# A change to a kernel

A Trainium2 kernel in raw Bass. Each change is traced through the code before it is run; then its result is given, and at the end why.

## The inputs

From the reference program:

~~~python
D_MODEL = 1024
BATCH = 1
SEQ = 256
DEPTH = 2
N_EVEN = (DEPTH + 1) // 2
N_ODD = DEPTH // 2
GLA_HEADS = 4
GLA_DK = 64
GLA_DV = 128
GLA_GATE_RANK = 16
GLA_GATE_TAU = 16.0
GLA_CHUNK = 64
DSA_HEADS = 4
DSA_HEAD_DIM = 128
IDX_HEADS = 8
IDX_DIM = 64
DSA_TOPK = 256
POOL_WINDOWS = (2, 4, 8, 16)
POOL_GROUPS = 4
POOL_CH = 128
SB_HEADS = 4
SB_HEAD_DIM = 128
BLOCK_Q = 128
ROPE_THETA = 10000.0
NORM_EPS = 1e-6
D_FF = ((8 * D_MODEL + 3 * 256 - 1) // (3 * 256)) * 256
AB_SPLITS = (GLA_HEADS * GLA_DK, GLA_HEADS * GLA_DK, GLA_HEADS * GLA_DV, GLA_GATE_RANK,
             GLA_HEADS * GLA_DV,
             DSA_HEADS * DSA_HEAD_DIM, DSA_HEADS * DSA_HEAD_DIM, DSA_HEADS * DSA_HEAD_DIM,
             IDX_HEADS * IDX_DIM, IDX_DIM, IDX_HEADS)
AB_IN = sum(AB_SPLITS)
D_MIX_AB = GLA_HEADS * GLA_DV + DSA_HEADS * DSA_HEAD_DIM
CD_SPLITS = (POOL_GROUPS * POOL_CH, SB_HEADS * SB_HEAD_DIM, SB_HEADS * SB_HEAD_DIM,
             SB_HEADS * SB_HEAD_DIM)
def setup_inputs(seed=0):
    out = dict(first_inputs(seed))
    for name, value in second_inputs(seed + 1).items():
        if name != "x":
            out[name + "_2"] = value
    return out
def setup_inputs(seed=0):
    import zlib
    import numpy as np
    out = dict(_drawn_inputs(seed))
    spreads = {}
    factors = {'gla_gate_b': 8.0,
     'dsa_q_norm': 5.413,
     'dsa_k_norm': 6.76,
     'sb_q_norm': 5.036,
     'sb_k_norm': 4.875,
     'lambda_q1_2': 6.035,
     'lambda_k1_2': 5.227,
     'lambda_q2_2': 2.91,
     'attn_subln_g_2': 4.968,
     'ffn_norm_g_2': 4.506,
     'final_norm_g_2': 2.716}
    for name, (base, spread) in spreads.items():
        noise = np.random.default_rng([zlib.crc32(name.encode()), seed]).standard_normal(out[name].shape)
        drawn = base * np.exp(spread * noise) if base else spread * noise
        out[name] = __import__('jax').numpy.asarray(drawn.astype(out[name].dtype))
    for name, factor in factors.items():
        out[name] = (out[name] * factor).astype(out[name].dtype)
    return out
~~~

## The kernel

This version passes the check below. Parts that the changes do not touch are left out, as marked.

~~~python
import math
import concourse.bass as bass
from concourse import mybir
from concourse.alu_op_type import AluOpType as ALU
F32 = mybir.dt.float32
F32R = mybir.dt.float32r
I32 = mybir.dt.int32
ACT = mybir.ActivationFunctionType
AX = mybir.AxisListType.X
T = 256
M = 16
L = T + M
D = 1024
KC = D // 128
# ... lines 15 to 21 left out
E_N = 16
CAP = 2 * L // E_N
# ... lines 24 to 28 left out
GATHERS = [(0, 2, 4), (2, 5, 4), (5, 10, 2), (10, E_N, 2)]
GATHER_AT = {(1, 2): (1, 0), (1, 3): (1, 1)}
# ... lines 31 to 33 left out
TILES = ((0, 128), (128, 128), (256, 16))
# ... lines 35 to 45 left out
def offsets(table):
    at, out = 0, {}
# ... lines 48 to 57 left out
NARROW, SMALL = 40 + 128, 16
# ... lines 59 to 85 left out
SPLIT_AT = {x: n for n, x in enumerate(SPLIT_UNITS)}
NSPLIT = 6
RMS = ["mix0", "dq0", "dq1", "go0", "go1", "dk0", "dk1", "ffn0", "mix1", "sq0", "sq1", "sk0", "sk1", "ffn1", "mix2"]
RMS += ["sl0", "sl1", "sl2", "sl3", "ffn2"]
RMS_AT = {x: n for n, x in enumerate(RMS)}
# ... lines 91 to 97 stand in the diff
        if i < 11:
            out += [("up", i, j, u) for j in range(2) for u in range(2)]
        if i:
            out += [("dn", i - 1, j, 0) for j in range(2)]
# ... lines 102 to 108 left out
        self.t, self.full, self.n, self.taken, self.before, self.done = t, full, n, taken, before, done
    def v(self, *shape):
        a = self.t[:, 0:math.prod(shape)]
        if len(shape) == 1:
            return a
        if len(shape) == 2:
            return a.rearrange("p (a b) -> p a b", b=shape[1])
        return a.rearrange("p (a b c) -> p a b c", b=shape[1], c=shape[2])
# ... lines 117 to 119 left out
        self.full = [nc.alloc_semaphore(f"full{i}") for i in range(NBANK)]
        self.taken = [nc.alloc_semaphore(f"taken{i}") for i in range(NBANK)]
        self.n_full, self.n_taken = [0] * NBANK, [0] * NBANK
        self.turn, self.held, self.uses = 0, {}, {}
    def take(self, key, takers=1, hold=False):
        while self.turn % NBANK in self.held.values():
            self.turn += 1
        i = self.turn % NBANK
        self.turn += 1
        before = self.n_taken[i]
        self.n_full[i] += 1
        self.n_taken[i] += takers
        if hold:
            self.held[key] = i
        assert key not in self.uses, key
        self.uses[key] = Use(self.t[i], self.full[i], self.n_full[i], self.taken[i], before, self.n_taken[i])
        return self.uses[key]
# ... lines 137 to 143 left out
    def v(self, a, b):
        return self.t[:, 0:a * b].rearrange("p (a b) -> p a b", b=b)
# ... lines 146 to 162 left out
        self.t, self.at = t, 0
    def take(self, *shape, at=None):
        n = math.prod(shape)
        o = self.at if at is None else at
        if at is None:
            self.at += n
        a = self.t[:, o:o + n]
        if len(shape) == 1:
            return a
        names = "abcd"[:len(shape)]
        spec = f"p ({' '.join(names)}) -> p {' '.join(names)}"
        return a.rearrange(spec, **{c: s for c, s in zip(names[1:], shape[1:])})
def flat(a):
    return a.rearrange("p a b -> p (a b)")
def bc(ap, *shape):
    return ap.to_broadcast([128, *shape])
SEMS = [
    "first_used", "vecs", "cols_in", "cond_in", "ones_in", "consts", "x", "pos", "narrow", "small", "gup", "later", "poolw", "ex0", "ex1", "ex2", "ex3", "ex4", "last0", "last1", "last2", "last3", "last4", "last5", "lastu0", "lastu1", "out",
    "czeros", "cols", "cond", "ada", "mod", "xr", "sa", "square", "squares", "ln", "rs", "hs", "hn",
    "angle", "trig", "g1one", "iwt", "gate_a", "gate_d", "decay_a", "decay_d", "cosm", "rope", "qeke", "kdqd", "atzero", "at", "relu", "score",
    "topk", "state", "ot", "nsq", "norm", "logit", "soft", "softmax", "silu_g", "mix",
# ... lines 184 to 190 stand in the diff
        sbt = nc.alloc_sbuf_tensor
        self.A, self.out = A, out
        self.sem = {n: nc.alloc_semaphore(n) for n in SEMS}
        with nc.sbuf_tensor("TAIL", [128, TAIL + SLOT], F32) as t:
# ... lines 195 to 207 left out
        self.HWC = sbt("HWC", [128, n], F32)
        self.H = self.HWC[:, 0:KC * L].rearrange("p (k t) -> p k t", k=KC)
        self.HX = self.H[:, :, M:L]
        self.WS = self.HWC[:, KC * L:KC * (L + SMALL)].rearrange("p (k t) -> p k t", k=KC)
        self.CL = self.HWC[:, KC * (L + SMALL):KC * (L + SMALL) + LN]
        self.X = sbt("X", [128, KC, L], F32)
# ... lines 214 to 234 left out
        self.diff.HL = self.HWCR[:, 0:KC * L].rearrange("p (k t) -> p k t", k=KC)
# ... lines 236 to 240 left out
        self.first = {x: Slot(t, self.sem[f"ex{i}"], 16, None) for i, (x, t) in enumerate(zip(keys, places))}
        for x, p, i in zip(BESIDE, keys[3:5], (3, 4)):
            self.first[x] = Slot(places[i], self.sem[f"ex{i}"], 32, self.first[p])
    def cc(self, name, a=0, b=None):
        if name in LOFF:
            o, n = LOFF[name]
            return self.CL[:, o:o + n]
        o, n = COFF[name]
        return self.C[:, o + a:o + (n if b is None else b)]
    def vv(self, name, a=0, b=None):
        o, n = VOFF[name]
        return self.VC[:, o + a:o + (n if b is None else b)]
# ... lines 253 to 286 left out
        self.mx, self.sm = [s.take(4), s.take(4)], [s.take(4), s.take(4)]
# ... lines 288 to 317 left out
class DiffViews:
    def __init__(self, t, r, s):
# ... lines 320 to 322 left out
        self.mx, self.sm = [t.take(3, 2) for _ in range(4)], [t.take(3, 2) for _ in range(4)]
# ... lines 324 to 330 left out
        assert t.at <= 2600 and s.at <= 21440 - 2600 - 4096 - KC * L, (t.at, s.at)
class ExpertViews:
    def __init__(self, s):
        self.LG = s.take(L)
        self.AFF, self.MSK, self.SV = s.take(3, 16), s.take(3, 16), s.take(3, 16)
        self.mx, self.sm = s.take(3), s.take(3)
# ... lines 337 to 343 stand in the diff
        self.OG, self.OGT, self.Y = s.take(3, E_N * 64), s.take(8, L), s.take(2, D)
        assert s.at <= o, s.at
        s.at = o
        self.XF = s.take(2, D, at=s.at)
        self.FT = s.take(3, D)
        self.XG = [s.take(KC, (GATHERS[0][1] - GATHERS[0][0]) * CAP)]
        s.at = 14336
# ... lines 351 to 358 stand in the diff
def pe_bank(nc, k, key, takers=1, hold=False):
    u = k.banks.take(key, takers, hold)
    if u.before:
        nc.tensor.wait_ge(u.taken, u.before)
    return u
def pe_busy(nc, k, u, n, cols=256):
    for _ in range(n):
        nc.tensor.matmul(u.t[:, 0:cols], k.cc("ones"), k.C[:, 0:cols], start=True, stop=True)
def pe_chunk(nc, k, key, wap, j, h, n, hn=None, busy=0):
    u = pe_bank(nc, k, key)
    pe_busy(nc, k, u, busy)
    for c in range(KC):
        if hn is not None:
            nc.tensor.wait_ge(k.sem["hn"], hn + c + 1)
        ins = nc.tensor.matmul(u.t[:, 0:n], wap[:, c, j * 128:(j + 1) * 128], h[:, c, :], start=c == 0, stop=c == KC - 1)
# ... lines 374 to 378 left out
        ins = nc.tensor.matmul(u.t[0:m, :], h[:, c, r:r + m], wap[:, c, :], start=c == 0, stop=c == KC - 1)
    ins.then_inc(u.full, 1)
    return u
class PeStat:
    def __init__(self, nc, k, name, c0):
        self.nc, self.k, self.name, self.c0, self.n, self.u = nc, k, name, c0, 0, None
    def upto(self, n):
# ... lines 386 to 388 left out
        while self.n < n:
            c = self.n
            nc.tensor.wait_ge(k.sem["square"], SQ[self.name] + c + 1)
            ins = nc.tensor.matmul(self.u.t[:, 0:L - c0], k.cc("ones"), k.H[:, c, c0:L], start=c == 0, stop=c == KC - 1)
# ... lines 393 to 396 left out
def pe_norm(nc, k, name, squares, sem, n):
# ... lines 398 to 400 left out
    nc.tensor.matmul(u.t[:, 0:m], k.cc("ones"), squares, start=True, stop=True).then_inc(u.full, 1)
# ... lines 402 to 404 left out
def pe_out_stat(nc, k, name, c0):
    u = pe_bank(nc, k, ("rms", name))
    nc.tensor.wait_ge(k.sem["squares"], 6 * OUT_STATS.index(name) + 6)
    nc.tensor.matmul(u.t[:, 0:L - c0], k.cc("ones"), k.H[:, 0, c0:L], start=True, stop=False)
    nc.tensor.wait_ge(k.sem["square"], SQ[name] + KC)
    nc.tensor.matmul(u.t[:, 0:L - c0], k.cc("ones"), k.H[:, KC - 1, c0:L], start=False, stop=True).then_inc(u.full, 1)
# ... lines 411 to 417 left out
def pe_ab(nc, k):
    pe, s, v, P, ring = nc.tensor, k.sem, k.ab, k.banks, k.ring
    ones = k.cc("ones")
# ... lines 421 to 472 left out
        ins = pe.matmul(u.t[:, 256 * i:256 * i + 256], v.G1[0:17, i * 128:(i + 1) * 128], k.GUP[:, :], start=True, stop=True)
# ... lines 474 to 486 left out
        ins = pe.transpose(u.v(2, 8)[:, i, :], v.IWR[0:8, i * 128:(i + 1) * 128], k.cc("ident")[0:8, 0:8])
# ... lines 488 to 607 left out
        per = 512 // nk
# ... lines 609 to 615 left out
    for i in (1, 0):
        LG = v.LG1 if i else v.LG0
# ... lines 618 to 656 left out
    pe, s, v, P = nc.tensor, k.sem, k.ffn[layer], k.banks
# ... lines 658 to 734 left out
def pe_cd(nc, k):
    pe, s, v, P, ring = nc.tensor, k.sem, k.cd, k.banks, k.ring
    def chunk(name, j, hn=None):
# ... lines 738 to 764 left out
    after = k.cc("after")
# ... lines 766 to 773 left out
    for hd in range(4):
# ... lines 775 to 780 left out
        pe.matmul(u.t[:, 128:T], v.V[:, 1, hd * 128:(hd + 1) * 128], v.LB[:, hd, 256:384], start=False, stop=True,
                  skip_group_check=True).then_inc(u.full, 1)
# ... lines 783 to 792 left out
def pe_diff(nc, k):
    pe, s, v, P, ring = nc.tensor, k.sem, k.diff, k.banks, k.ring
# ... lines 795 to 868 left out
        P0 = v.PB[hd % 2][0]
# ... lines 870 to 920 left out
    for j in range(1, 4):
        chunk("cb", j)
    pe.wait_ge(s["onorm"], 4)
    for j in range(4):
# ... lines 925 to 961 stand in the diff
    pe.wait_ge(s["rtop"], 10)
    for i, (r, m) in enumerate(TILES):
        ins = pe.transpose(u.v(3, 16)[0:m, i, :], v.WK[0:16, 6 + r:6 + r + m], ident[0:16, 0:16])
    ins.then_inc(u.full, 1)
    u = pe_bank(nc, k, "rank")
    pe_busy(nc, k, u, 1)
    t = P["picked"]
    pe.wait_ge(t.taken, t.done)
    for i, (r, m) in enumerate(TILES):
        for j in range(i + 1):
            km = TILES[j][1]
            lt = k.cc("before")[0:km, 0:m] if j == i else ones[0:km, 0:m]
            ins = pe.matmul(u.v(3, 16)[0:m, i, :], lt, v.MSK[0:km, j, :], start=j == 0, stop=j == i)
    ins.then_inc(u.full, 1)
    for i in range(3):
# ... lines 977 to 1008 stand in the diff
    def back_map(g):
        u = pe_bank(nc, k, ("back", g))
        for i, (r, m) in enumerate(TILES):
            pe.wait_ge(s["og"], i + 1)
            ins = pe.transpose(u.t[0:NP, r:r + m], v.OG[0:m, i, g * 128:g * 128 + NP], ident[0:m, 0:m])
        ins.then_inc(u.full, 1)
    def gate_up(e, i):
# ... lines 1016 to 1018 left out
        pieces = (e, i) == (E_N - 1, 3)
        if not pieces:
            pe.wait_ge(wu.sem, wu.n)
# ... lines 1022 to 1029 stand in the diff
            pe.matmul(u.t[0:CAP, :], xs, wg.v(KC, 512)[:, c, :], start=c == 0, stop=c == KC - 1)
            ins = pe.matmul(u.t[64:64 + CAP, :], xs, wu.v(KC, 512)[:, c, :], start=c == 0, stop=c == KC - 1)
            if e == 0 and i < 2 and c in (1, 3, 5):
                ins.then_inc(s["first_used"], 1)
# ... lines 1034 to 1042 left out
    def down(e, i, u):
# ... lines 1044 to 1056 left out
        if i < 3:
            ins.then_inc(s["edown"], 1)
# ... lines 1059 to 1068 left out
    def turn_residual(i):
        t = P["comb", 6, KC - 1]
        pe.wait_ge(t.taken, t.done)
        for half in range(2):
            u = pe_bank(nc, k, ("fin", i, half), hold=True)
            for c in range(4):
                pe.matmul(u.t[:, c * 128:(c + 1) * 128], k.X[:, 4 * half + c, M + 128 * i:M + 128 * i + 128], ident,
                          start=c == 0, stop=False, skip_group_check=True)
    def combine_last():
        t = P["eo", E_N - 1]
        pe.wait_ge(t.taken, t.done)
        pe.wait_ge(P["back", 7].taken, P["back", 7].done)
        for i in range(2):
            for half in range(2):
# ... lines 1083 to 1091 stand in the diff
        if e and e % 2 == 0:
            combine(e // 2 - 1)
        for i in range(1, 4):
# ... lines 1095 to 1100 stand in the diff
        u = pe_bank(nc, k, ("eo", e), takers=2, hold=True)
        down(e, 0, u)
        turn_hidden(e, 3)
        for i in range(1, 4):
# ... lines 1105 to 1117 left out
def act_out(nc, u, dst, src, f=ACT.Copy, **kw):
    nc.scalar.wait_ge(u.full, u.n)
    nc.scalar.activation(dst, src, f, **kw).then_inc(u.taken, 1)
def act_rms(nc, k, name, ps, n, a):
    i, s, u = RMS_AT[name], k.sem, k.banks["rms", name]
    nc.scalar.wait_ge(u.full, u.n)
    nc.scalar.activation(a, ps, ACT.Ln, bias=k.cc("eps"), scale=1.0 / n).then_inc(s["ln"], 1)
    nc.scalar.wait_ge(s["ln"], 2 * i + 1)
    nc.scalar.activation(a, a, ACT.Exp, scale=-0.5).then_inc(s["ln"], 1)
def act_stat(nc, k, name, c0):
    act_rms(nc, k, name, k.banks["rms", name].t[:, 0:L - c0], D, k.RS[:, 2, 0:L - c0])
def act_head(nc, k, name, m):
    act_rms(nc, k, name, k.banks["rms", name].t[:, :], 128, m[:, 3, :])
def act_square(nc, k, c0, c, u=None, n=None):
    if u is not None:
        nc.scalar.wait_ge(u.taken, u.done if n is None else n)
    nc.scalar.activation(k.H[:, c, c0:L], k.X[:, c, c0:L], ACT.Square).then_inc(k.sem["square"], 1)
def act_shift(nc, k, name, layer):
    nc.scalar.wait_ge(k.sem["sa"], sa_done(layer, 0))
    for c in range(KC):
        nc.scalar.wait_ge(k.sem["hs"], HS[name] + c + 1)
        h = k.H[:, c, M:L]
        nc.scalar.activation(h, h, ACT.Identity, bias=k.shift(layer, 0)[:, c:c + 1]).then_inc(k.sem["hn"], 1)
def act_ab(nc, k, high):
    act, s, v, P = nc.scalar, k.sem, k.ab, k.banks
# ... lines 1143 to 1151 left out
    for c in range(KC):
# ... lines 1153 to 1158 left out
        act.activation(h, h, ACT.Identity, bias=k.shift(0, 0)[:, c:c + 1], scale=k.SA[:, 0, c:c + 1]).then_inc(s["hn"], 1)
# ... lines 1160 to 1167 left out
    act.activation(v.GT, v.GT, ACT.Exp, scale=-1.0).then_inc(s["gate_a"], 1)
    act.wait_ge(s["gate_a"], 1)
    act.activation(v.GT, v.GT, ACT.Ln, bias=k.cc("one")).then_inc(s["gate_a"], 1)
# ... lines 1171 to 1179 left out
    def chunk(name, j, dst, scale=1.0):
# ... lines 1181 to 1188 left out
    act.activation(v.E2, v.E1, ACT.Exp, scale=-1.0).then_inc(s["decay_a"], 1)
# ... lines 1190 to 1218 left out
    def square(buf, src):
# ... lines 1220 to 1252 left out
    for n, i in enumerate((1, 0)):
        LG = v.LG1 if i else v.LG0
# ... lines 1255 to 1306 left out
    act, s, v, P = nc.scalar, k.sem, k.ffn[layer], k.banks
# ... lines 1308 to 1342 left out
def act_cd(nc, k, high):
    act, s, v, P = nc.scalar, k.sem, k.cd, k.banks
# ... lines 1345 to 1348 left out
    def square(buf, src):
# ... lines 1350 to 1393 left out
def act_diff(nc, k, split):
    act, s, v, P = nc.scalar, k.sem, k.diff, k.banks
    act_out(nc, P["lam"], v.LM[:, 2:4], P["lam"].t[:, 0:2], ACT.Exp)
    act_stat(nc, k, "mix2", 0)
    for c in range(KC):
        act.wait_ge(s["hn"], HN["mix2"] + c + 1)
        act.activation(v.HH[:, c, :], k.H[:, c, :], ACT.Copy).then_inc(s["dhh"], 1)
# ... lines 1401 to 1468 left out
    pv(3)
    subln(3)
    for c in range(KC):
# ... lines 1472 to 1494 stand in the diff
        if 4 * e + i >= 2:
            t = P["egu", e, i - 2] if i >= 2 else P["egu", e - 1, i + 2]
# ... lines 1497 to 1514 stand in the diff
        act.wait_ge(u.full, u.n)
        if e == 0:
            act.wait_ge(s["yzero"], 1)
        if g >= 2:
            t = P["comb", g - 2, KC - 1]
            act.wait_ge(t.full, t.n)
        act.activation(v.Y[r:r + CAP, g % 2, 0:512], u.t[0:CAP, :], ACT.Copy).then_inc(u.taken, 1)
    def squares(i, half):
        u, n = P["fin", i, half], 2 * i + half
        act.wait_ge(u.full, u.n)
        act.activation(k.HWC[:, 512 * n:512 * n + 512], u.t[:, :], ACT.Square, accum_out=v.ss[:, i, half:half + 1]).then_inc(u.taken, 1)
    def root(i):
        a = v.fr[:, i, 1:2]
        act.wait_ge(s["fin_rs"], 5 * i + 1)
        act.activation(a, v.fr[:, i, 0:1], ACT.Ln, bias=k.cc("eps"), scale=1.0 / D).then_inc(s["fin_root"], 1)
        act.wait_ge(s["fin_root"], 2 * i + 1)
        act.activation(a, a, ACT.Exp, scale=-0.5).then_inc(s["fin_root"], 1)
    def final(i):
        x = v.XF[:, i, 512:1024]
        act.wait_ge(s["weighed"], 2 * i + 2)
        act.wait_ge(s["fin_rs"], 5 * i + 5)
        act.activation(x, x, ACT.Identity, scale=v.fr[:, i, 3:4]).then_inc(s["final_a"], 1)
# ... lines 1537 to 1552 left out
def dve_rms_begin(nc, k, name, ps, n, r, v, a):
    i, s, u = RMS_AT[name], k.sem, k.banks["rms", name]
    nc.vector.wait_ge(s["ln"], 2 * i + 1)
    nc.vector.tensor_scalar(v, ps, 1.0 / n, EPS, ALU.mult, ALU.add).then_inc(u.taken, 1)
    nc.vector.wait_ge(s["ln"], 2 * i + 2)
    nc.vector.tensor_tensor(r, a, a, ALU.mult).then_inc(s["rs"], 1)
def dve_rms_end(nc, k, name, r, v, a):
    i, s, u = RMS_AT[name], k.sem, k.banks["rms", name]
    nc.vector.wait_ge(u.taken, u.done)
    nc.vector.wait_ge(s["rs"], 3 * i + 1)
    nc.vector.scalar_tensor_tensor(out=v, in0=v, scalar=-0.5, in1=r, op0=ALU.mult, op1=ALU.mult).then_inc(s["rs"], 1)
    nc.vector.wait_ge(s["rs"], 3 * i + 2)
    nc.vector.scalar_tensor_tensor(out=r, in0=v, scalar=1.5, in1=a, op0=ALU.add, op1=ALU.mult).then_inc(s["rs"], 1)
# ... lines 1566 to 1568 left out
def rms_done(name):
    return 3 * RMS_AT[name] + 3
def dve_stat(nc, k, name, c0):
    n = L - c0
    dve_rms(nc, k, name, k.banks["rms", name].t[:, 0:n], D, k.RS[:, 0, 0:n], k.RS[:, 1, 0:n], k.RS[:, 2, 0:n])
def dve_heads(nc, k, name, bufs, src, weight):
# ... lines 1575 to 1577 left out
    def end(z):
        m, n, x = bufs[z], f"{name}{z}", src[:, 512 * z:512 * z + 512]
        dve_rms_end(nc, k, n, m[:, 1, :], m[:, 2, :], m[:, 3, :])
        nc.vector.wait_ge(k.sem["rs"], rms_done(n))
# ... lines 1582 to 1621 left out
    nc.vector.wait_ge(k.sem["rs"], rms_done(name))
# ... lines 1623 to 1625 left out
def dve_normed(nc, k, name, c0, weight):
    nc.vector.wait_ge(k.sem["rs"], rms_done(name))
    for c in range(KC):
        nc.vector.scalar_tensor_tensor(out=k.H[:, c, c0:L], in0=k.X[:, c, c0:L], scalar=weight[:, c:c + 1], in1=k.RS[:, 0, 0:L - c0],
                                       op0=ALU.mult, op1=ALU.mult).then_inc(k.sem["hn"], 1)
# ... lines 1631 to 1637 left out
    s, done = k.sem, 6 * OUT_STATS.index(stat)
# ... lines 1639 to 1646 left out
            nc.vector.tensor_tensor(k.H[:, 0, c0:L], k.H[:, 0, c0:L], k.H[:, c - 1, c0:L], ALU.add).then_inc(s["squares"], 1)
def dve_ab(nc, k, low):
    dve, s, v, P = nc.vector, k.sem, k.ab, k.banks
# ... lines 1650 to 1688 left out
    for i in range(4):
        p = 2.0 ** (2 - 9 * (i + 1))
        part = math.floor(rest / p) * p if i < 3 else rest
# ... lines 1692 to 1740 left out
    at = [0]
# ... lines 1742 to 1802 left out
    for n, i in enumerate((1, 0)):
        LG, nk = (v.LG1 if i else v.LG0), 128 * (i + 1)
        dve.wait_ge(s["topk"], 18 if i else 36)
        per = 512 // nk
# ... lines 1807 to 1814 left out
        dve.tensor_reduce(v.mx[i], LG, AX, ALU.max, negate=True).then_inc(s["soft"], 1)
    for n, i in enumerate((1, 0)):
        LG = v.LG1 if i else v.LG0
# ... lines 1818 to 1858 left out
    dve, s, v, P = nc.vector, k.sem, k.ffn[layer], k.banks
# ... lines 1860 to 1911 left out
    dve, s, v, P = nc.vector, k.sem, k.cd, k.banks
# ... lines 1913 to 1959 left out
def dve_diff(nc, k, split):
    dve, s, v, P = nc.vector, k.sem, k.diff, k.banks
# ... lines 1962 to 1983 left out
    def attend(hd):
        mx, sm = v.mx[hd], v.sm[hd]
        P0, P1 = v.PB[hd % 2]
# ... lines 1987 to 2007 left out
    def subln(hd):
# ... lines 2009 to 2011 left out
        dve.tensor_scalar(o, o, k.vv("subln"), 1.0 - LAM0, ALU.mult, ALU.mult).then_inc(s["osub"], 1)
        dve.wait_ge(s["osub"], hd + 1)
        dve.wait_ge(s["rs"], rms_done(f"sl{hd}"))
# ... lines 2015 to 2023 left out
    def convolve(j):
# ... lines 2025 to 2027 left out
        for t in (1, 2):
            dve.wait_ge(s["conv"], 3 * j + t)
            dve.scalar_tensor_tensor(out=v.CX[:, j, :], in0=v.U[:, j, t:L + t], scalar=cv[:, t, j:j + 1], in1=v.CX[:, j, :],
                                     op0=ALU.mult, op1=ALU.add).then_inc(s["conv"], 1)
# ... lines 2032 to 2069 left out
    split.upto(24)
    convolve(2)
    convolve(3)
    convolved(0)
# ... lines 2074 to 2088 stand in the diff
        else:
            dve.wait_ge(u.taken, u.done)
        dve.reciprocal(v.sm[0:m, i:i + 1], v.sm[0:m, i:i + 1]).then_inc(s["raff"], 1)
        dve.wait_ge(s["raff"], 2 * i + 1)
        dve.tensor_scalar(v.AFF[0:m, i, :], v.AFF[0:m, i, :], v.sm[0:m, i:i + 1], None, ALU.mult).then_inc(s["raff"], 1)
    u = P["affinity"]
# ... lines 2095 to 2101 stand in the diff
        dve.max(v.m8[0:16, :], v.WK[0:16, :]).then_inc(s["rtop"], 1)
        dve.wait_ge(s["rtop"], 2 * n + 1)
        dve.match_replace(v.WK[0:16, :], v.m8[0:16, :], v.WK[0:16, :], -1.0).then_inc(s["rtop"], 1)
    u = P["picked"]
    dve.wait_ge(u.full, u.n)
    for i, (r, m) in enumerate(TILES):
        dve.tensor_scalar(v.MSK[0:m, i, :], u.v(3, 16)[0:m, i, :], 0.0, None, ALU.is_lt).then_inc(s["rmask"] if i < 2 else u.taken, 1)
# ... lines 2109 to 2120 stand in the diff
                                         op0=ALU.add, op1=ALU.mult).then_inc(s["rank"] if i < 2 else u.taken, 1)
                if i < 2:
                    dve.wait_ge(s["rank"], i + 1)
                else:
                    dve.wait_ge(u.taken, u.done)
            o = v.OH[0:m, i, a * CAP:b * CAP].rearrange("p (e s) -> p e s", s=CAP)
# ... lines 2127 to 2136 stand in the diff
        if n >= 2:
            t = P["eturn", e, i - 2] if i >= 2 else P["eturn", e - 1, i + 2]
            dve.wait_ge(t.full, t.n)
        dve.tensor_tensor(v.HT[0:CAP, i % 2, :], u.t[64:64 + CAP, :], v.SG[0:CAP, i % 2, :], ALU.mult).then_inc(u.taken, 1)
    def turned(e, i):
# ... lines 2142 to 2146 left out
        dve.tensor_copy(v.HD[e % 2][:, 4 * i:4 * i + 4, :], u.v(4, CAP)).then_inc(u.taken, 1)
    def combine(g):
        for c in range(KC):
            u = P["comb", g, c]
            dve.wait_ge(u.full, u.n)
            if c == 0:
                t = P["diff", "out", KC - 1] if g == 0 else P["comb", g - 1, KC - 1]
                dve.wait_ge(t.taken, t.done)
# ... lines 2155 to 2166 stand in the diff
        dve.wait_ge(u.full, u.n)
        if e == 0:
            dve.wait_ge(s["yzero"], 1)
        if g >= 2:
            t = P["comb", g - 2, KC - 1]
            dve.wait_ge(t.full, t.n)
        dve.tensor_copy(v.Y[r:r + CAP, g % 2, 512:1024], u.t[64:64 + CAP, :]).then_inc(u.taken, 1)
    def weighed(i, half):
        u = P["fin", i, half]
        dve.wait_ge(u.taken, u.done)
        dve.tensor_tensor(v.XF[:, i, half * 512:half * 512 + 512], u.t[:, :], k.CB[:, half * 512:half * 512 + 512], ALU.mult).then_inc(s["weighed"], 1)
    def sums(i):
        f, n = v.fr[:, i, :], 5 * i
        for half in range(2):
            u = P["fin", i, half]
            dve.wait_ge(u.taken, u.done)
        dve.tensor_tensor(f[:, 0:1], v.ss[:, i, 0:1], v.ss[:, i, 1:2], ALU.add).then_inc(s["fin_rs"], 1)
        dve.wait_ge(s["fin_rs"], n + 1)
        dve.tensor_scalar(f[:, 2:3], f[:, 0:1], 1.0 / D, EPS, ALU.mult, ALU.add).then_inc(s["fin_rs"], 1)
    def root(i):
        f, n = v.fr[:, i, :], 5 * i
        dve.wait_ge(s["fin_root"], 2 * i + 2)
        dve.tensor_tensor(f[:, 3:4], f[:, 1:2], f[:, 1:2], ALU.mult).then_inc(s["fin_rs"], 1)
        dve.wait_ge(s["fin_rs"], n + 3)
        dve.scalar_tensor_tensor(out=f[:, 2:3], in0=f[:, 2:3], scalar=-0.5, in1=f[:, 3:4], op0=ALU.mult, op1=ALU.mult).then_inc(s["fin_rs"], 1)
        dve.wait_ge(s["fin_rs"], n + 4)
        dve.scalar_tensor_tensor(out=f[:, 3:4], in0=f[:, 2:3], scalar=1.5, in1=f[:, 1:2], op0=ALU.add, op1=ALU.mult).then_inc(s["fin_rs"], 1)
    def final(i):
        x = v.XF[:, i, 0:512]
        dve.wait_ge(s["weighed"], 2 * i + 1)
        dve.wait_ge(s["fin_rs"], 5 * i + 5)
        dve.tensor_scalar(x, x, v.fr[:, i, 3:4], None, ALU.mult).then_inc(s["final_d"], 1)
    dve.wait_ge(s["fin_in"], 16)
# ... lines 2200 to 2220 left out
    pool, s, v, P = nc.gpsimd, k.sem, k.ab, k.banks
# ... lines 2222 to 2249 left out
def pool_cd(nc, k):
    pool, s, v, P = nc.gpsimd, k.sem, k.cd, k.banks
    pool.wait_ge(P["rms", "mix1"].full, P["rms", "mix1"].n)
# ... lines 2253 to 2255 left out
def pool_diff(nc, k):
    pool, s, v, P = nc.gpsimd, k.sem, k.diff, k.banks
    pool.wait_ge(s["later"], 16)
    pool.wait_ge(P["rms", "mix2"].full, P["rms", "mix2"].n)
    for n, (name, src) in enumerate((("q2", v.Q), ("k2", v.K))):
        for j in range(4):
            pool.wait_ge(P[name, j].taken, P[name, j].done)
            if 4 * n + j >= 2:
# ... lines 2264 to 2273 stand in the diff
    pool.wait_ge(s["yzero"], 1)
    pool.memset(v.OG.rearrange("p a b -> p (a b)"), 0.0).then_inc(s["ogzero"], 1)
    pool.wait_ge(s["onehot"], 6)
    pool.wait_ge(s["ogzero"], 1)
    for i, (r, m) in enumerate(TILES):
        o = v.OH[0:m, i, :].rearrange("p (e s) -> p e s", s=CAP)
        af = v.AFF[0:m, i, :].rearrange("p (e a) -> p e a", a=1).to_broadcast([m, E_N, CAP])
        pool.tensor_tensor(v.OG[0:m, i, :].rearrange("p (e s) -> p e s", s=64)[:, :, 0:CAP], o, af, ALU.mult).then_inc(s["og"], 1)
# ... lines 2282 to 2286 left out
def sp_weight(nc, k, key, src):
    w = k.ring[key]
    if w.prev is not None:
        nc.sync.wait_ge(*w.prev.left)
    nc.sync.dma_start(w.t[:, 0:src.shape[1]], src).then_inc(w.sem, 16)
def sync_program(nc, k):
    sp, s, A, P = nc.sync, k.sem, k.A, k.banks
# ... lines 2294 to 2296 left out
    def ffn(layer):
        for key in ffn_loads(layer, EXTRA[layer]):
            kind, _, i = key
# ... lines 2300 to 2303 left out
    sp.dma_start(k.C8, A["c_cols"]).then_inc(s["cols_in"], 16)
    sp.dma_start(k.X[:, :, :], A["xt"].rearrange("p (k t) -> p k t", k=KC)).then_inc(s["x"], 16)
    sp.dma_start(k.C[:, 0:CFIRST], A["consts"][:, 0:CFIRST]).then_inc(s["ones_in"], 16)
    ada(0, 2)
    sp.dma_start(k.VC[:, 0:VN], A["vecs"]).then_inc(s["vecs"], 16)
    ada(0, 0)
    sp.dma_start(k.ab.WN, A["narrow"].rearrange("p (k t) -> p k t", k=KC)).then_inc(s["narrow"], 16)
    sp.dma_start(k.ab.POS, A["pos"].broadcast_to([128, T])).then_inc(s["pos"], 16)
    ada(0, 3, 1)
    sp.dma_start(k.GUP[:, :], A["gup"]).then_inc(s["gup"], 16)
    w_in = A["ab_w_in"]
    sp.dma_start(k.C[:, CFIRST:CN], A["consts"][:, CFIRST:CN]).then_inc(s["consts"], 16)
    sp_weight(nc, k, "iq", w_in[0])
    sp_weight(nc, k, "gqk", w_in[1])
    sp.dma_start(k.CB[:, :], A["c"].broadcast_to([128, D])).then_inc(s["cond_in"], 16)
    ada(0, 4)
    sp_weight(nc, k, "gv", w_in[2])
    sp.dma_start(k.CL[:, :], A["later"]).then_inc(s["later"], 16)
    sp.dma_start(k.WS[:, :, :], A["small"].rearrange("p (k t) -> p k t", k=KC)).then_inc(s["small"], 16)
# ... lines 2323 to 2336 left out
    sp.wait_ge(u.full, u.n)
    sp.dma_start(k.cd.PW, A["pool_w"].rearrange("g c d -> c g d")).then_inc(s["poolw"], 16)
# ... lines 2339 to 2350 left out
    names = {"g": "w_gate_2", "u": "w_up_2", "d": "w_down_2"}
    for i in range(2):
        for x in "gu":
            sp_weight(nc, k, (x, 0, i), A[names[x]][0, i])
    u = P["diff", "out", 0]
    sp.wait_ge(u.full, u.n)
# ... lines 2357 to 2371 stand in the diff
        for q in range(4):
            for x, e, j in tiles:
                w = k.ring[x, e, j]
                if q < 3:
                    sp.wait_ge(s["first_used"], 3 * i + q + 1)
                else:
                    sp.wait_ge(*w.prev.left)
                a, b = SLOT // 4 * q, SLOT // 4 * (q + 1)
                sp.dma_start(w.t[:, a:b], A[names[x]][e, j][:, a:b]).then_inc(w.sem, 16)
    for e in range(E_N):
        if e:
            for i in range(4):
                for x in "gu":
                    if (x, e, i) in BESIDE:
                        w = k.first[x, e, i]
                        sp.wait_ge(*w.prev.left)
                        sp.dma_start(w.t, A[names[x]][e, i]).then_inc(w.sem, 16)
                    elif (x, e, i) not in QUARTERS and (x, e, i) != ("u", E_N - 1, 3):
                        sp_weight(nc, k, (x, e, i), A[names[x]][e, i])
        if e == 2:
            sp.wait_ge(*k.first["g", 1, 3].left)
            sp.dma_start(k.CB[:, :], A["fin"].broadcast_to([128, D])).then_inc(s["fin_in"], 16)
        if e == E_N - 1:
            w = k.ring["u", e, 3]
            sp.wait_ge(*w.prev.left)
            for c in range(2):
                a, b = 2 * D * c, 2 * D * (c + 1)
                sp.dma_start(w.t[:, a:b], A["w_up_2"][e, 3][:, a:b]).then_inc(s[f"lastu{c}"], 16)
# ... lines 2400 to 2402 left out
    for i, n, first in ((2, 2, 0), (3, 4, 2)):
        w = k.ring["d", E_N - 1, i]
        sp.wait_ge(*w.prev.left)
        for c in range(n):
            a, b = SLOT // n * c, SLOT // n * (c + 1)
            sp.dma_start(w.t[:, a:b], A["w_down_2"][E_N - 1, i][:, a:b]).then_inc(s[f"last{first + c}"], 16)
    od, XF = k.out.rearrange("(i t) f -> t i f", t=128), k.ex.XF
    for i in range(2):
        sp.wait_ge(s["final_d"], i + 1)
        sp.dma_start(od[:, i, 0:512], XF[:, i, 0:512]).then_inc(s["out"], 16)
        sp.wait_ge(s["final_a"], i + 1)
        sp.dma_start(od[:, i, 512:1024], XF[:, i, 512:1024]).then_inc(s["out"], 16)
    sp.wait_ge(s["out"], 64)
# ... lines 2416 to 2440 left out
    same = (p[:, None] // 64) == (p[None, :] // 64)
# ... lines 2442 to 2470 left out
    def columns(a, starts, n=512):
# ... lines 2472 to 2526 left out
~~~

## The check

Each version is built for the chip and then run in the instruction-level simulator with its race detector on. The run must end, and the outputs must be finite and agree with the reference within bounds. A version can fail by a data race, a semaphore race, a deadlock, NaN or inf, wrong values, a read of memory that it has not written, or a refusal by the build. The simulator fills memory that was never written with NaN and refuses most reads of bytes that still belong to an earlier tile.

## Change 1, to the kernel above

~~~diff
--- before.py
+++ after.py
@@ -91,7 +91,7 @@
 OUT_STATS = ["ffn0", "ffn1", "ffn2"]
 SQ = {"mix0": 0, "ffn0": 8, "mix1": 16, "ffn1": 24, "mix2": 32, "ffn2": 40}
 HS = {"ffn0": 0, "mix1": 8, "ffn1": 16}
-HN = {"mix0": 0, "mix1": 8, "mix2": 16, "ffn2": 24}
+HN = {"mix0": 0, "mix1": 8, "mix2": 16}
 def ffn_units():
     out = []
     for i in range(12):
@@ -184,7 +184,7 @@
     "hh", "hl", "hi", "lo", "unit", "silu", "hidhi", "hid",
     "uzero", "sabs", "sexp", "lsig", "stick", "pzero", "pool",
     "split_hi", "split_lo", "dhh", "dhl", "lam_d", "lam_a", "dcos", "drope", "amax", "aexp", "asoft", "osq", "osub", "onorm", "czero", "conv",
-    "wkzero", "rmax", "rexp", "raff", "rtop", "rmask", "rank", "onehot", "ogzero", "og", "yzero", "esilu", "edown", "fin_in", "fin_sq", "fin_rs", "fin_root", "weighed", "final_d", "final_a",
+    "routed", "sel", "wkzero", "rscaled", "rmax", "rexp", "raff", "rtop", "rmask", "rank", "onehot", "ogzero", "og", "yzero", "esilu", "edown", "fin_in", "fin_sq", "fin_rs", "fin_root", "weighed", "final_d", "final_a",
 ]
 class Kit:
     def __init__(self, nc, A, out):
@@ -337,7 +337,9 @@
         self.WK = s.take(6 + L)
         self.m8 = s.take(8)
         self.OH = s.take(3, E_N * CAP)
-        assert 4 + KC * L <= s.at <= 2432, s.at
+        assert 4 + KC * L <= s.at, s.at
+        self.GAIN, self.SEL, self.RQ = s.take(KC), s.take(16), s.take(3, 3)
+        assert s.at <= 2432, s.at
         s.at = 2432
         self.EX = [s.take(SLOT, at=s.at), s.take(SLOT, at=s.at + SLOT)]
         o = s.at + 2 * SLOT
@@ -351,8 +353,8 @@
         self.EX.append(s.take(SLOT, at=s.at))
         self.XG += [s.take(KC, (b - a) * CAP) for a, b, _ in GATHERS[1:]]
         odd = s.take(16, CAP)
-        self.XT = s.take(D, at=s.at)
         self.HT, self.SG = s.take(2, 512), s.take(2, 512)
+        self.XT = s.take(512, at=s.at)
         self.HD = [s.take(16, CAP), odd]
         self.ss, self.fr = s.take(2, 2), s.take(2, 4)
         assert s.at <= 21440, s.at
@@ -925,37 +927,46 @@
         t = P["cb", j]
         pe.wait_ge(t.taken, t.done)
     pe_out_proj(nc, k, "diff", [("o2", 0), ("o2", 1)], v.MIX, L)
-    pe_out_stat(nc, k, "ffn2", 0)
 def pe_experts(nc, k):
     pe, s, v, P, ring = nc.tensor, k.sem, k.ex, k.banks, k.ring
     ident, ones = k.cc("ident"), k.cc("ones")
     u = pe_bank(nc, k, "router")
-    pe.wait_ge(s["small"], 16)
-    pe_busy(nc, k, u, 7)
+    pe.wait_ge(s["routed"], 1)
     for c in range(KC):
-        pe.wait_ge(s["hn"], HN["ffn2"] + c + 1)
-        ins = pe.matmul(u.t[0:16, 0:L], k.WS[:, c, :], k.H[:, c, :], start=c == 0, stop=c == KC - 1)
+        t, o = P["diff", "out", c], 32 * (c % 4)
+        pe.wait_ge(t.taken, t.done)
+        a, n = KC * L + SMALL * c, 2 * SMALL if c < 4 else SMALL
+        ins = pe.matmul(u.t[o:o + n, 0:L], k.HWC[:, a:a + n], k.X[:, c, :], start=c < 4, stop=c >= 4)
     ins.then_inc(u.full, 1)
-    u = pe_bank(nc, k, "route", takers=2)
+    u = pe_bank(nc, k, ("rms", "ffn2"))
+    pe.wait_ge(s["squares"], 6 * OUT_STATS.index("ffn2") + 6)
+    for i, (r, m) in enumerate(TILES):
+        pe.matmul(u.t[:, i:i + 1], k.HWC[:, r:r + 128], ones[:, 0:1], start=i == 0, stop=False, skip_group_check=True)
+    pe.wait_ge(s["square"], SQ["ffn2"] + KC)
+    for i, (r, m) in enumerate(TILES):
+        ins = pe.matmul(u.t[0:m, i:i + 1], k.H[:, KC - 1, r:r + m], ones[:, 0:1], start=False, stop=True, skip_group_check=True)
+    ins.then_inc(u.full, 1)
+    u = pe_bank(nc, k, "route")
     t = P["router"]
     pe.wait_ge(t.taken, t.done)
+    pe.wait_ge(s["sel"], 1)
     for i, (r, m) in enumerate(TILES):
-        ins = pe.transpose(u.v(3, 16)[0:m, i, :], v.LG[0:16, r:r + m], ident[0:16, 0:16])
+        ins = pe.matmul(u.v(3, 16)[0:m, i, :], v.LG[:, r:r + m], v.SEL, start=True, stop=True)
     ins.then_inc(u.full, 1)
     def turn_tokens(i):
         r, m = TILES[i]
         for half in range(2):
             u = pe_bank(nc, k, ("tokens", i, half))
             for c in range(4):
-                ins = pe.transpose(u.t[0:m, c * 128:(c + 1) * 128], k.H[:, half * 4 + c, r:r + m], ident)
+                ins = pe.transpose(u.t[0:m, c * 128:(c + 1) * 128], k.X[:, half * 4 + c, r:r + m], ident)
             ins.then_inc(u.full, 1)
     turn_tokens(0)
+    turn_tokens(1)
     u = pe_bank(nc, k, "affinity")
     for i, (r, m) in enumerate(TILES):
         pe.wait_ge(s["raff"], 2 * i + 2)
         ins = pe.transpose(u.t[0:16, r:r + m], v.AFF[0:m, i, :], ident[0:m, 0:m])
     ins.then_inc(u.full, 1)
-    turn_tokens(1)
     turn_tokens(2)
     u = pe_bank(nc, k, "picked")
     pe_busy(nc, k, u, 7)
@@ -977,32 +988,30 @@
         for half in range(2):
             t = P["tokens", i, half]
             pe.wait_ge(t.taken, t.done)
-    def gather_first():
-        a, b, _ = GATHERS[0]
-        n = (b - a) * CAP
-        for half in range(2):
-            u = pe_bank(nc, k, ("picks", half))
-            if half == 0:
-                pe_busy(nc, k, u, 1)
-            for i, (r, m) in enumerate(TILES):
-                if half == 0:
-                    pe.wait_ge(s["onehot"], i + 1)
-                ins = pe.matmul(u.t[0:n, :], v.OH[0:m, i, a * CAP:b * CAP], v.FT[0:m, i, half * 512:half * 512 + 512], start=i == 0, stop=i == 2)
-            ins.then_inc(u.full, 1)
-        for half in range(2):
-            u, t = pe_bank(nc, k, ("gather", 0, half)), P["picks", half]
-            pe.wait_ge(t.taken, t.done)
-            for c in range(4):
-                o = half * 512 + c * 128
-                ins = pe.transpose(u.v(4, n)[:, c, :], v.XT[0:n, o:o + 128], ident[0:n, 0:n])
-            ins.then_inc(u.full, 1)
+    def pick(e):
+        u = pe_bank(nc, k, ("picks", e), takers=2)
+        if e == 0:
+            pe_busy(nc, k, u, 1)
+        for i, (r, m) in enumerate(TILES):
+            pe.wait_ge(s["onehot"], i + 1 + 3 * e)
+            for half in range(2):
+                ins = pe.matmul(u.t[64 * half:64 * half + CAP, :], v.OH[0:m, i, e * CAP:(e + 1) * CAP],
+                                v.FT[0:m, i, half * 512:half * 512 + 512], start=i == 0, stop=i == 2)
+        ins.then_inc(u.full, 1)
+    def turn_picks(e):
+        u, t = pe_bank(nc, k, ("gather", 0, e)), P["picks", e]
+        pe.wait_ge(t.taken, t.done)
+        for c in range(KC):
+            r, o = 64 * (c // 4), 128 * (c % 4)
+            ins = pe.transpose(u.v(KC, CAP)[:, c, :], v.XT[r:r + CAP, o:o + 128], ident[r:r + CAP, r:r + CAP])
+        ins.then_inc(u.full, 1)
     def gather(g, part):
         a, b, n = GATHERS[g]
         u = pe_bank(nc, k, ("gather", g, part))
         for c in range(n):
             for i, (r, m) in enumerate(TILES):
                 if part == 0 and c == 0:
-                    pe.wait_ge(s["onehot"], i + 1 if g == 0 else i + 4)
+                    pe.wait_ge(s["onehot"], i + 4)
                 ins = pe.matmul(u.v(n, (b - a) * CAP)[:, c, :], v.FT[0:m, i, (n * part + c) * 128:(n * part + c + 1) * 128],
                                 v.OH[0:m, i, a * CAP:b * CAP], start=i == 0, stop=i == 2)
         ins.then_inc(u.full, 1)
@@ -1022,8 +1031,11 @@
         for c in range(KC):
             if pieces and c % 4 == 0:
                 pe.wait_ge(s[f"lastu{c // 4}"], 16)
+            if i == 0 and e < GATHERS[0][1] and c == 0:
+                t = P["gather", 0, e]
+                pe.wait_ge(t.taken, t.done)
             for g, (a, _, n) in enumerate(GATHERS):
-                if i == 0 and e == a and c % n == 0:
+                if g and i == 0 and e == a and c % n == 0:
                     t = P["gather", g, c // n]
                     pe.wait_ge(t.taken, t.done)
             xs = k.tokens_of(e, c)
@@ -1083,9 +1095,12 @@
                 u = P["fin", i, half]
                 pe.matmul(u.t[:, :], v.OGT[0:NP, 7, M + 128 * i:M + 128 * i + 128], v.Y[0:NP, 1, half * 512:half * 512 + 512],
                           start=False, stop=True, skip_group_check=True).then_inc(u.full, 1)
-    gather_first()
+    pick(0)
+    turn_picks(0)
     for e in range(E_N):
         gate_up(e, 0)
+        if e == 0:
+            pick(1)
         if 1 <= e <= 4:
             back_map(2 * e - 2)
             back_map(2 * e - 1)
@@ -1095,6 +1110,8 @@
             if e == E_N - 1 and i < 3:
                 turn_residual(i - 1)
             gate_up(e, i)
+            if (e, i) == (0, 1):
+                turn_picks(1)
             turn_hidden(e, i - 1)
             if (e, i) in GATHER_AT:
                 gather(*GATHER_AT[e, i])
@@ -1472,23 +1489,24 @@
         act_square(nc, k, 0, c, P["diff", "out", c])
 def act_experts(nc, k):
     act, s, v, P = nc.scalar, k.sem, k.ex, k.banks
-    act_stat(nc, k, "ffn2", 0)
-    act_out(nc, P["router"], v.LG[0:16, :], P["router"].t[0:16, 0:L])
-    u = P["route"]
-    act.wait_ge(u.taken, u.done - 1)
+    act_out(nc, P["router"], v.LG, P["router"].t[:, 0:L])
+    act_rms(nc, k, "ffn2", P["rms", "ffn2"].t[:, 0:3], D, v.RQ[:, 2, :])
+    u, roots = P["route"], v.RQ[:, 0, :]
+    act.wait_ge(u.full, u.n)
+    act.wait_ge(s["rscaled"], 1)
     for i, (r, m) in enumerate(TILES):
-        act.activation(v.AFF[0:m, i, :], u.v(3, 16)[0:m, i, :], ACT.Exp, bias=v.mx[0:m, i:i + 1],
+        act.activation(v.AFF[0:m, i, :], u.v(3, 16)[0:m, i, :], ACT.Exp, bias=v.mx[0:m, i:i + 1], scale=roots[0:m, i:i + 1],
                        accum_out=v.sm[0:m, i:i + 1]).then_inc(s["rexp"] if i < 2 else u.taken, 1)
     def turn_tokens(i):
         m = TILES[i][1]
         for half in range(2):
-            act_out(nc, P["tokens", i, half], v.FT[0:m, i, half * 512:half * 512 + 512], P["tokens", i, half].t[0:m, :])
+            act_out(nc, P["tokens", i, half], v.FT[0:m, i, half * 512:half * 512 + 512], P["tokens", i, half].t[0:m, :],
+                    scale=roots[0:m, i:i + 1])
     for i in range(3):
         turn_tokens(i)
-    def gather(g, part):
-        a, b, n = GATHERS[g]
-        u = P["gather", g, part]
-        act_out(nc, u, v.XG[g][:, n * part:n * (part + 1), :], u.v(n, (b - a) * CAP))
+    def pick(e):
+        u = P["picks", e]
+        act_out(nc, u, v.XT[0:CAP, :], u.t[0:CAP, :])
     def gate(e, i):
         u = P["egu", e, i]
         act.wait_ge(u.full, u.n)
@@ -1497,18 +1515,18 @@
             act.wait_ge(t.taken, t.done)
         act.activation(v.SG[0:CAP, i % 2, :], u.t[0:CAP, :], ACT.Silu).then_inc(s["esilu"], 1)
     act_table(nc, SET_SILU)
-    u = P["picks", 0]
-    act_out(nc, u, v.XT[0:2 * CAP, 0:512], u.t[0:2 * CAP, :])
-    gather(0, 0)
+    pick(0)
     for e in range(E_N):
         gate(e, 0)
+        if e == 0:
+            t = P["gather", 0, 0]
+            act.wait_ge(t.full, t.n)
+            pick(1)
         if 1 <= e <= 4:
             for g in (2 * e - 2, 2 * e - 1):
                 act_out(nc, P["back", g], v.OGT[0:NP, g, :], P["back", g].t[0:NP, 0:L])
         for i in range(1, 4):
             gate(e, i)
-            if (e, i) in GATHER_AT and GATHER_AT[e, i][1] % 2 == 0:
-                gather(*GATHER_AT[e, i])
         if e == E_N - 1:
             act_table(nc, SET_EXP)
         u, g, r = P["eo", e], e // 2, 64 * (e % 2)
@@ -2074,15 +2092,21 @@
     subln(3)
     for j in range(1, 4):
         convolved(j)
+    groups = k.cc("ident").rearrange("p (g e) -> p e g", e=32)[:, 0:16, :]
+    dve.tensor_reduce(k.ex.SEL, groups, AX, ALU.add).then_inc(s["sel"], 1)
     dve_out_proj(nc, k, "diff", L, 0, None, "ffn2")
 def dve_experts(nc, k):
     dve, s, v, P = nc.vector, k.sem, k.ex, k.banks
-    dve_stat(nc, k, "ffn2", 0)
-    dve_normed(nc, k, "ffn2", 0, k.vv("ffn2"))
-    u = P["route"]
+    u, t, roots = P["route"], P["rms", "ffn2"], v.RQ[:, 0, :]
+    dve_rms_begin(nc, k, "ffn2", t.t[:, 0:3], D, roots, v.RQ[:, 1, :], v.RQ[:, 2, :])
     dve.wait_ge(u.full, u.n)
-    for i, (r, m) in enumerate(TILES):
-        dve.tensor_reduce(v.mx[0:m, i:i + 1], u.v(3, 16)[0:m, i, :], AX, ALU.max, negate=True).then_inc(s["rmax"] if i < 2 else u.taken, 1)
+    dve.wait_ge(s["wkzero"], 2)
+    for a, b, m in ((0, 2, 128), (2, 3, TILES[2][1])):
+        dve.tensor_reduce(v.mx[0:m, a:b], u.v(3, 16)[0:m, a:b, :], AX, ALU.max, negate=True).then_inc(s["rmax"], 1)
+    dve_rms_end(nc, k, "ffn2", roots, v.RQ[:, 1, :], v.RQ[:, 2, :])
+    dve.wait_ge(s["rs"], rms_done("ffn2"))
+    dve.wait_ge(s["rmax"], 2)
+    dve.tensor_tensor(v.mx, v.mx, roots, ALU.mult).then_inc(s["rscaled"], 1)
     for i, (r, m) in enumerate(TILES):
         if i < 2:
             dve.wait_ge(s["rexp"], i + 1)
@@ -2095,7 +2119,6 @@
     dve.wait_ge(u.full, u.n)
     dve.tensor_copy(v.WK[0:16, 6:6 + L], u.t[0:16, 0:L]).then_inc(u.taken, 1)
     dve.wait_ge(u.taken, u.done)
-    dve.wait_ge(s["wkzero"], 1)
     for n in range(5):
         if n:
             dve.wait_ge(s["rtop"], 2 * n)
@@ -2109,12 +2132,22 @@
     t, u = u, P["rank"]
     dve.wait_ge(u.full, u.n)
     dve.wait_ge(t.taken, t.done)
+    def weighed_by(n, part, m):
+        return v.GAIN[:, n * part:n * (part + 1)].rearrange("p (a b) -> p a b", b=1).to_broadcast([128, n, m])
     def gather(g, part):
         a, b, n = GATHERS[g]
-        u = P["gather", g, part]
+        u, m = P["gather", g, part], (b - a) * CAP
         dve.wait_ge(u.full, u.n)
-        dve.tensor_copy(v.XG[g][:, n * part:n * (part + 1), :], u.v(n, (b - a) * CAP)).then_inc(u.taken, 1)
-    for a, b in ((0, 2), (2, E_N)):
+        dve.tensor_tensor(v.XG[g][:, n * part:n * (part + 1), :], u.v(n, m), weighed_by(n, part, m), ALU.mult).then_inc(u.taken, 1)
+    def pick(e):
+        u = P["picks", e]
+        dve.wait_ge(u.full, u.n)
+        dve.tensor_copy(v.XT[64:64 + CAP, :], u.t[64:64 + CAP, :]).then_inc(u.taken, 1)
+    def gather_picks(e):
+        u = P["gather", 0, e]
+        dve.wait_ge(u.full, u.n)
+        dve.tensor_tensor(v.XG[0][:, :, e * CAP:(e + 1) * CAP], u.v(KC, CAP), weighed_by(KC, 0, CAP), ALU.mult).then_inc(u.taken, 1)
+    for a, b in ((0, 1), (1, E_N)):
         for i, (r, m) in enumerate(TILES):
             if a == 0:
                 dve.scalar_tensor_tensor(out=v.SV[0:m, i, :], in0=u.v(3, 16)[0:m, i, :], scalar=1.0, in1=v.MSK[0:m, i, :],
@@ -2127,10 +2160,9 @@
             io = k.cc("iota")[0:m, :].rearrange("p (a s) -> p a s", a=1).to_broadcast([m, b - a, CAP])
             sv = v.SV[0:m, i, a:b].rearrange("p (e a) -> p e a", a=1).to_broadcast([m, b - a, CAP])
             dve.tensor_tensor(o, io, sv, ALU.is_equal).then_inc(s["onehot"], 1)
-    u = P["picks", 1]
-    dve.wait_ge(u.full, u.n)
-    dve.tensor_copy(v.XT[0:2 * CAP, 512:1024], u.t[0:2 * CAP, :]).then_inc(u.taken, 1)
-    gather(0, 1)
+    pick(0)
+    dve.wait_ge(s["routed"], 2)
+    gather_picks(0)
     def hidden(e, i):
         u, n = P["egu", e, i], 4 * e + i
         dve.wait_ge(s["esilu"], n + 1)
@@ -2155,12 +2187,16 @@
             dve_residual(nc, k, u, u.t[:, 0:L], c, 0, None)
     for e in range(E_N):
         hidden(e, 0)
+        if e == 0:
+            pick(1)
         if e and e % 2 == 0:
             combine(e // 2 - 1)
         for i in range(1, 4):
             hidden(e, i)
+            if (e, i) == (0, 1):
+                gather_picks(1)
             turned(e, i - 1)
-            if (e, i) in GATHER_AT and GATHER_AT[e, i][1] % 2 == 1:
+            if (e, i) in GATHER_AT:
                 gather(*GATHER_AT[e, i])
         turned(e, 3)
         u, g, r = P["eo", e], e // 2, 64 * (e % 2)
@@ -2264,10 +2300,16 @@
                 pool.wait_ge(s["drope"], 4 * n + j - 1)
             pool_cos(nc, k, v.bufs[j % 2][:, 0, 0:L], src[:, j, :], k.cc("cos2"), "dcos")
     pool.memset(v.U[:, :, :], 0.0).then_inc(s["czero"], 1)
+    pool.wait_ge(s["small"], 16)
+    pool.wait_ge(s["vecs"], 16)
+    gain = k.vv("ffn2")
+    pool.tensor_tensor(k.WS, k.WS, gain.rearrange("p (c a) -> p c a", a=1).to_broadcast([128, KC, SMALL]), ALU.mult).then_inc(s["routed"], 1)
+    pool.tensor_copy(k.ex.GAIN, gain).then_inc(s["routed"], 1)
 def pool_experts(nc, k):
     pool, s, v, P = nc.gpsimd, k.sem, k.ex, k.banks
     pool.wait_ge(P["rms", "ffn2"].full, P["rms", "ffn2"].n)
     pool.memset(v.WK[0:16, 0:6], 2.0).then_inc(s["wkzero"], 1)
+    pool.memset(v.mx, 0.0).then_inc(s["wkzero"], 1)
     u = P["egu", 0, 3]
     pool.wait_ge(u.full, u.n)
     pool.memset(v.Y[32:64, :, :], 0.0).then_inc(s["yzero"], 1)
@@ -2357,15 +2399,13 @@
     first = list(k.first.items())
     for (x, e, i), w in first[0:3]:
         sp.dma_start(w.t, A[names[x]][e, i]).then_inc(w.sem, 16)
-    for x in "gu":
-        sp_weight(nc, k, (x, 0, 2), A[names[x]][0, 2])
+    sp_weight(nc, k, ("g", 0, 2), A["w_gate_2"][0, 2])
     (x, e, i), w = first[3]
-    sp.wait_ge(s["hn"], HN["ffn2"] + KC)
+    sp.wait_ge(s["routed"], 2)
     sp.dma_start(w.t, A[names[x]][e, i]).then_inc(w.sem, 16)
-    for i in range(3):
-        for half in range(2):
-            u = P["tokens", i, half]
-            sp.wait_ge(u.full, u.n)
+    sp_weight(nc, k, ("u", 0, 2), A["w_up_2"][0, 2])
+    u = P["rms", "ffn2"]
+    sp.wait_ge(u.full, u.n)
     (x, e, i), w = first[4]
     sp.dma_start(w.t, A[names[x]][e, i]).then_inc(w.sem, 16)
     for i, tiles in enumerate((QUARTERS[0:2], QUARTERS[2:4])):
~~~

### Trace

1. Hunks in order.
 - `HN` loses `ffn2`. `SEMS` gains `routed`, `sel` and `rscaled`.
 - `ExpertViews` gains `GAIN`, `SEL` and `RQ`. `XT` shrinks to 512 and moves after `HT`/`SG`.
 - PE: the router reads raw `k.X` into four quadrants. Root sums land in 3 columns. `route` becomes a matmul with `SEL`, and tokens come from `k.X`. `affinity` moves. `pick`/`turn_picks` replace `gather_first`, and `gate_up` gets a new wait.
 - ACT: 128-row `LG`, a 3-column root, scaled exp and tokens, half of each pick.
 - DVE: `SEL` reduction, max times root, gains applied in all gathers, one-hot split (0,1),(1,16).
 - Pool: scales `WS`, copies `GAIN`, zeroes `mx`.
 - SP: new waits ahead of `first[3]` and `first[4]`; `u,0,2` moves.

2. Space. L=272 and CAP=34. LG 272, AFF/MSK/SV 144, mx/sm 6, WK 278, m8 8 and OH 1632 sum to 2340 if the allocator starts at 0. 2340 is at least 4+2176=2180. GAIN ends at 2348, SEL at 2364 and RQ at 2373, under 2432. The assertions hold.

3. Router arithmetic. For c=0..3, `n`=32 columns starting at `KC*L+16c` give WS_c and WS_(c+1), written to partitions 32c..32c+31 with start. For c=4..7, 16 columns accumulate on rows 32(c-4)..+15. Each start clears only its own quadrant's bits, as the Trainium skill's PSUM page states, so the four groups do not disturb each other. Rows 16..31 of each quadrant are finite extra products. c=3 reads columns 48..79 of 128, in bounds. ACT then reads 128 rows, all written.

4. `SEL`: `ident` viewed as `p e g`, e<16, summed over four g, is 1 where p%32==e. LG.T times SEL sums the four partial rows and multiplies the extra rows by 0. PE waits `sel` 1 and `P["router"].taken`. The transposed logits are correct.

5. Who scales `WS`? Pool waits `small` and `vecs`, multiplies in place and increments `routed` to 1; the copy takes it to 2. PE waits 1; SP and DVE wait 2. Both increments come from one in-order queue.

6. Root sums. i=0 starts; i=1,2 find cleared bits and overwrite their own columns. For i=2, `HWC[:, 256:384]` spills into H chunk 1, whose squares exist after `squares` 18, so rows 16..127 of column 2 are finite and positive. Chunk 7 then adds to rows 0..127, 0..127 and 0..15. Ln therefore sees positive values in every row. The DVE operation increments `taken` only after `ln` 2i+1, so ACT's PSUM read is over.

7. Softmax. Pool zeroes `mx` after the rms bank is full. DVE waits `wkzero` 2 (also covering WK), reduces [128,2] and [16,1], waits `rmax` 2 and `rms_done`, multiplies, and raises `rscaled`. ACT waits `rscaled` 1, so exp(root·logit − root·max) has ordered operands and ACT and DVE do not touch the route bank together. `takers` is 1 and ACT's third exp increments it; DVE's i=2 wait uses that. Counts agree.

8. Could `affinity` after `turn_tokens(1)` lock? Token evacuation by ACT waits for `rscaled`, which needs route, rms and `wkzero` 2. DVE's `raff` needs `rexp`. Neither needs `affinity`, so no cycle appears.

9. Gain. FT holds x·root. `gather_picks` covers all 8 chunks with `GAIN[:,0:8]`; `gather(1,1)` uses GAIN 4..7; parts of width 2 reach 6..7. DVE has one PSUM input each time. `gate_up(0,0)` and `gate_up(1,0)` wait `gather 0,e`; the `g and` clause skips only group 0. Every group-0 expert is weighted once.

10. Picks. Rows 0..33 and 64..97 of one bank: ACT reads quadrants 0-1 and DVE 2-3, which the PSUM page allows concurrently. The waits `i+1+3e` give 1..3 and 4..6 against two one-hot rounds of three. Pool still waits 6.

11. XT reuse. ACT waits `gather 0,0` full before `pick(1)`; DVE passed that wait in `gather_picks(0)`. XT (512) sits over HD[0] (544), not over HT or SG. The first HD[0] write is `turned(0,0)`, after `gather_picks(1)` waits for the transposes of XT. Order by engine: PE gate_up(0,0), pick 1, gate_up(0,1), turn_picks(1), turn_hidden(0,0); DVE hidden 0, pick 1, hidden 1, gather 1, turned 0; ACT gate 0, pick 1, gate 1. The sequences match without a cycle.

12. `turn_picks` reads XT at base 0 for c<4 and base 64 for c>=4, into one bank. The identity slice has the matching base. The PSUM page warns that two TensorE writes from different row tiles of one tiling mode into one bank and quadrant collide on silicon. Whether the simulator models two writes of one in-order engine that way is not shown. This remains a risk of B.

13. SP. `first[3]` drops the `hn` wait for `routed` 2. Would VC or RS still be read? SP has already waited for `P["diff","out",0].full`, which needs every MIX chunk, hence every `subln` and convolution; the projection takes `None` as gate, and the ffn2 root now uses RQ. The remaining VC reader, the gain, is Pool's, closed by `routed` 2. `first[4]` waits for the rms bank, after PE's last H and WS reads; tokens read X.

14. Early writes. Pool writes GAIN (2340..2347) during the diff part, and DVE writes SEL before the projection. Does a diff view live there? The `t` views may reach 2600 and most of their lines are left out; the kept assertion places GAIN past 2180. No printed line puts a live tile at 2340. LG and RQ are written after the router bank or rms bank is full, after the last MIX read.

15. X reuse: `combine(0)` changes `k.X` only after comb banks fill, later on PE than all token transposes. The old H readers are gone, and `squares` rewrites HWC only at the end.

16. Nothing printed fails for certain. The riskiest accesses are GAIN written early, whose neighbours are unseen, and the two row tiles sharing a bank. XT over HD[0] is closed by `gather_picks(1)` ahead of `turned(0, 0)`. The forecast is a pass, with a race as the main alternative.

Verdict before the run: it passes the check (chance of passing: 72 in 100).

### Result

The version failed with a data race.

~~~text
PsumBankConflict: PSUM bank conflict (core 0): PE WRITE(P0) and the earlier PE WRITE(P0) both use PSUM bank 0, partitions 0-31, and nothing orders them: the earlier instruction is PE instruction #4674 and engine PE is only synchronized with PE instructions through #4670. PSUM collision: two Tensor Engine matmuls from different row tiles (stationary operands at SBUF partitions 0 and 64, tiling mode 64x128) write the same PSUM bank quadrant (partitions 0-127 and 0-127) without ordering. The PE array runs different row tiles of one tiling mode concurrently; on trn2 this is NRT error 1004 (PSUM_COLLISION) at 4 or more fp32 columns per matmul and silently wrong sums at 1-2 columns.
Prior Instruction I-5469 :  PE Matmult out=[dt.float32@P0_set+102:[[512, 128], [1, 34]]] in=[dt.float32@C_set+132:[[1574, 34], [1, 34]], dt.float32@SCR5_set+21120:[[21440, 34], [1, 128]]] start_tensor_calc=True stop_tensor_calc=True is_transpose=True tile_size=(64, 128) tile_position=(0, 0) 
Current Instruction I-5470 :  PE Matmult out=[dt.float32@P0_set+136:[[512, 128], [1, 34]]] in=[dt.float32@C_set+100932:[[1574, 34], [1, 34]], dt.float32@SCR5_set+1392896:[[21440, 34], [1, 128]]] start_tensor_calc=True stop_tensor_calc=True is_transpose=True tile_size=(64, 128) tile_position=(64, 0) 
~~~

## Trying a fix

Step 12 found this fault. I-5469 is `turn_picks(0)` at c=3 (base 0, columns from 102), I-5470 is c=4 (base 64, columns from 136), both in P0. PE needs a completion wait between the two row tiles, in every call; `pick` uses one base.

~~~diff
--- before.py
+++ after.py
@@ -183,5 +183,5 @@
     "topk", "state", "ot", "nsq", "norm", "logit", "soft", "softmax", "silu_g", "mix",
     "hh", "hl", "hi", "lo", "unit", "silu", "hidhi", "hid",
-    "uzero", "sabs", "sexp", "lsig", "stick", "pzero", "pool",
+    "uzero", "sabs", "sexp", "lsig", "stick", "pzero", "pool", "picks_low",
     "split_hi", "split_lo", "dhh", "dhl", "lam_d", "lam_a", "dcos", "drope", "amax", "aexp", "asoft", "osq", "osub", "onorm", "czero", "conv",
     "routed", "sel", "wkzero", "rscaled", "rmax", "rexp", "raff", "rtop", "rmask", "rank", "onehot", "ogzero", "og", "yzero", "esilu", "edown", "fin_in", "fin_sq", "fin_rs", "fin_root", "weighed", "final_d", "final_a",
@@ -1004,4 +1004,7 @@
         for c in range(KC):
             r, o = 64 * (c // 4), 128 * (c % 4)
+            if c == 4:
+                ins.then_inc(s["picks_low"], 1)
+                pe.wait_ge(s["picks_low"], e + 1)
             ins = pe.transpose(u.v(KC, CAP)[:, c, :], v.XT[r:r + CAP, o:o + 128], ident[r:r + CAP, r:r + CAP])
         ins.then_inc(u.full, 1)
~~~

The c=3 transpose raises `picks_low` on completion, and matmuls complete in order, so the wait for e+1 puts all base-0 writes before the first base-64 write. The calls give counts 1 and 2, and PE waits only on its own earlier instruction, so no cycle arises. The patch needs one more semaphore. A second fault in the later expert code, such as the reuse of `XT` or an early load, could still show; that is the main doubt. Chance of passing: 80 in 100.

The patched version passed the check.

The run confirms that a completion wait between the two row tiles is enough for the check; the patched version was not run on a chip. It cures the fault: `picks_low` reaches e+1 only after the base-0 transposes of that call. It gives up the overlap of the two row tiles in `turn_picks` and uses one more semaphore. The printed lines show no second place to mend.

## Why change 1 failed

The rule is on the Trainium skill's PSUM page: different row tiles of one tiling mode must not write one bank and quadrant unordered, and disjoint columns do not help. Before the change each half had its own bank, and both halves read `v.XT[0:n, ...]` from partition 0, so neither condition was met. On a chip the page measured error 1004 at 4 or more fp32 columns per matmul, and each of these writes has 34.

The trace in hindsight. Step 12 found the place and cited the right rule, then left it open: "Whether the simulator models two writes of one in-order engine that way is not shown." It treated one engine's queue as possible protection. The PSUM page denies this for row tiles of one tiling mode, and a data race fails a version. The printed `r, o = 64 * (c // 4), 128 * (c % 4)`, the single `pe_bank` before the loop and the absence of a wait inside it were enough, on every schedule.

Step 16 then ranked this collision beside a doubt about `GAIN` that no printed line settled, though the collision was certain. "Nothing printed fails for certain" was false.

Step 10 holds: its two readers use different quadrants. The early `GAIN` write that steps 14 and 16 feared also stands in the patched version, which passed.

To carry over. When a change makes matmuls or transposes read operands from different start partitions, list the output bank and quadrants of neighbouring ones. Different row tiles of one tiling mode need separate banks or quadrants, or an ordering wait or an explicit drain between them, because TensorE issue order does not separate them.
